# Rework of the modulation dot products on the Vector engine: bias folded into the reduction, waits between reductions dropped, unused context stream skipped

A Trainium2 kernel in raw Bass, reviewed for correctness before it was run.

## The reference

~~~python
import jax, jax.numpy as jnp
from jax import lax
import numpy as np
D_MODEL = 1024
BATCH = 1
SEQ = 512
DEPTH = 2
GRID_W = 64
CTX_LEN = 256
MIX_WIDTH = D_MODEL
RET_WIDTH = MIX_WIDTH // 2
RET_HEADS = 8
RET_HEAD_DIM = RET_WIDTH // RET_HEADS
FOURIER_WIDTH = MIX_WIDTH // 4
FOURIER_GROUPS = 4
CONV_WIDTH = MIX_WIDTH // 4
CONV_GROUPS = 4
CHUNK = 128
ROPE_BASE = 10000.0
FFN_HIDDEN = ((8 * D_MODEL // 3 + 127) // 128) * 128
EPS = 1e-6
Q0 = 0
K0 = Q0 + RET_WIDTH
V0 = K0 + RET_WIDTH
G0 = V0 + RET_WIDTH
F0 = G0 + RET_WIDTH
CB0 = F0 + FOURIER_WIDTH
CC0 = CB0 + CONV_WIDTH
CH0 = CC0 + CONV_WIDTH
IN_WIDTH = CH0 + CONV_WIDTH
kernel_name = 'hybrid_retention_fourier_shortconv_dit'
def rmsnorm(x, g=None):
    xf = x.astype(jnp.float32)
    y = xf * lax.rsqrt(jnp.mean(xf * xf, axis=-1, keepdims=True) + EPS)
    if g is not None:
        y = y * g.astype(jnp.float32)
    return y.astype(x.dtype)
def dwconv3(x, w):
    xp = jnp.pad(x, ((0, 0), (1, 1), (0, 0)))
    return xp[:, :-2] * w[0] + xp[:, 1:-1] * w[1] + xp[:, 2:] * w[2]
def axial_rope(T):
    rows = T // GRID_W
    row = jnp.repeat(jnp.arange(rows, dtype=jnp.float32), GRID_W)
    col = jnp.tile(jnp.arange(GRID_W, dtype=jnp.float32), rows)
    n_freq = RET_HEAD_DIM // 4
    freq = ROPE_BASE ** (-jnp.arange(n_freq, dtype=jnp.float32) / n_freq)
    ang = jnp.concatenate([row[:, None] * freq, col[:, None] * freq], axis=-1)
    return jnp.cos(ang)[None, :, None, :], jnp.sin(ang)[None, :, None, :]
def apply_rope(t, cos, sin):
    half = t.shape[-1] // 2
    t1, t2 = t[..., :half], t[..., half:]
    return jnp.concatenate([t1 * cos - t2 * sin, t1 * sin + t2 * cos], axis=-1)
def _to_chunks(t):
    B, T, H, d = t.shape
    return t.reshape(B, T // CHUNK, CHUNK, H, d)
def _state_decay(log_decay):
    i = jnp.arange(CHUNK, dtype=jnp.float32)
    zeta = jnp.exp(log_decay[:, None] * (CHUNK - 1.0 - i))
    return zeta, jnp.exp(log_decay * CHUNK)
def _chunk_states(kc, vc, log_decay, init):
    zeta, chunk_decay = _state_decay(log_decay)
    u = jnp.einsum('bnjhd,hj,bnjhe->nbhde', kc, zeta, vc)
    def step(state, u_n):
        return chunk_decay[None, :, None, None] * state + u_n, state
    final, prev = lax.scan(step, init, u)
    return prev, final
def retention_scan(q, k, v, log_decay, init):
    B, T, H, d = q.shape
    i = jnp.arange(CHUNK, dtype=jnp.float32)
    diff = i[:, None] - i[None, :]
    intra = jnp.where(diff >= 0, jnp.exp(log_decay[:, None, None] * jnp.maximum(diff, 0.0)), 0.0)
    xi = jnp.exp(log_decay[:, None] * (i + 1.0))
    qc, kc, vc = _to_chunks(q), _to_chunks(k), _to_chunks(v)
    scores = jnp.einsum('bnihd,bnjhd->bnhij', qc, kc) * intra
    o_intra = jnp.einsum('bnhij,bnjhe->bnihe', scores, vc)
    prev, final = _chunk_states(kc, vc, log_decay, init)
    o_cross = jnp.einsum('bnihd,hi,nbhde->bnihe', qc, xi, prev)
    return (o_intra + o_cross).reshape(B, T, H, d), final
def fourier_mix(f):
    B, T, Cf = f.shape
    fg = f.astype(jnp.float32).reshape(B, T, FOURIER_GROUPS, Cf // FOURIER_GROUPS)
    out = jnp.fft.fft2(fg, axes=(1, 3), norm='ortho').real
    return out.reshape(B, T, Cf).astype(f.dtype)
def _heads(a, B, T):
    return a.astype(jnp.float32).reshape(B, T, RET_HEADS, RET_HEAD_DIM)
def token_mixers(p, log_decay_f, log_decay_b, init_f, init_b, conv_w, rope):
    B, T, _ = p.shape
    q = _heads(p[..., Q0:K0], B, T)
    k = _heads(p[..., K0:V0], B, T) * RET_HEAD_DIM ** -0.5
    v = _heads(p[..., V0:G0], B, T)
    if rope is not None:
        cos, sin = rope
        q = apply_rope(q, cos, sin)
        k = apply_rope(k, cos, sin)
    o_f, s_f = retention_scan(q, k, v, log_decay_f, init_f)
    o_b, s_b = retention_scan(q[:, ::-1], k[:, ::-1], v[:, ::-1], log_decay_b, init_b)
    o = o_f + o_b[:, ::-1]
    o = o * lax.rsqrt(jnp.mean(o * o, axis=-1, keepdims=True) + EPS)
    ret = o.reshape(B, T, RET_WIDTH).astype(p.dtype) * jax.nn.silu(p[..., G0:F0])
    four = fourier_mix(p[..., F0:CB0])
    conv = p[..., CB0:CC0] * dwconv3(p[..., CC0:CH0] * p[..., CH0:IN_WIDTH], conv_w)
    return jnp.concatenate([ret, four, conv], axis=-1), s_f, s_b
def conv_ffn(h, w_up, w_conv, w_down):
    u = dwconv3(h @ w_up, w_conv)
    val, gate = jnp.split(u, 2, axis=-1)
    return (val * jax.nn.silu(gate)) @ w_down
def setup_inputs(seed: int = 0) -> dict:
    key = jax.random.key(seed)
    ks = jax.random.split(key, 14)
    f32 = jnp.float32
    def nrm(k, shape, scale):
        return jax.random.normal(k, shape, f32) * scale
    base = np.log(2.0 ** (5.0 + np.arange(RET_HEADS)) - 1.0).astype(np.float32)
    return {
        'x': nrm(ks[0], (BATCH, SEQ, D_MODEL), 1.0),
        'c': nrm(ks[1], (BATCH, D_MODEL), 1.0),
        'ctx': nrm(ks[2], (BATCH, CTX_LEN, D_MODEL), 1.0),
        'c_ctx': nrm(ks[3], (D_MODEL,), 1.0),
        'w_mod': nrm(ks[4], (DEPTH, D_MODEL, 6 * D_MODEL), D_MODEL ** -0.5),
        'b_mod': nrm(ks[5], (DEPTH, 6 * D_MODEL), 0.02),
        'w_in': nrm(ks[6], (DEPTH, D_MODEL, IN_WIDTH), D_MODEL ** -0.5),
        'ret_decay_logit': jnp.asarray(base) + nrm(ks[7], (DEPTH, 2, RET_HEADS), 0.1),
        'mix_conv_w': nrm(ks[8], (DEPTH, 3, CONV_WIDTH), 3 ** -0.5),
        'w_out': nrm(ks[9], (DEPTH, MIX_WIDTH, D_MODEL), MIX_WIDTH ** -0.5),
        'ffn_w_up': nrm(ks[10], (DEPTH, D_MODEL, 2 * FFN_HIDDEN), D_MODEL ** -0.5),
        'ffn_conv_w': nrm(ks[11], (DEPTH, 3, 2 * FFN_HIDDEN), 3 ** -0.5),
        'ffn_w_down': nrm(ks[12], (DEPTH, FFN_HIDDEN, D_MODEL), FFN_HIDDEN ** -0.5),
        'final_norm_g': 1.0 + nrm(ks[13], (D_MODEL,), 0.05),
    }
def reference(x, c, ctx, c_ctx, w_mod, b_mod, w_in, ret_decay_logit, mix_conv_w, w_out,
              ffn_w_up, ffn_conv_w, ffn_w_down, final_norm_g):
    B, T, _ = x.shape
    Bc, Lc, _ = ctx.shape
    rope = axial_rope(T)
    zero_state = jnp.zeros((Bc, RET_HEADS, RET_HEAD_DIM, RET_HEAD_DIM), jnp.float32)
    silu_c = jax.nn.silu(c)
    silu_cc = jax.nn.silu(c_ctx)
    for l in range(DEPTH):
        last = l == DEPTH - 1
        sh1, sc1, g1, sh2, sc2, g2 = jnp.split((silu_c @ w_mod[l] + b_mod[l])[:, None, :], 6, axis=-1)
        csh1, csc1, cg1, csh2, csc2, cg2 = jnp.split(silu_cc @ w_mod[l] + b_mod[l], 6)
        log_decay = jax.nn.log_sigmoid(ret_decay_logit[l].astype(jnp.float32))
        hc = rmsnorm(ctx) * (1 + csc1) + csh1
        if last:
            kv = hc @ w_in[l][:, K0:G0]
            kc = _heads(kv[..., :RET_WIDTH], Bc, Lc) * RET_HEAD_DIM ** -0.5
            vc = _heads(kv[..., RET_WIDTH:], Bc, Lc)
            st_f = _chunk_states(_to_chunks(kc), _to_chunks(vc), log_decay[0], zero_state)[1]
            st_b = _chunk_states(_to_chunks(kc[:, ::-1]), _to_chunks(vc[:, ::-1]), log_decay[1], zero_state)[1]
        else:
            y_c, st_f, st_b = token_mixers(hc @ w_in[l], log_decay[0], log_decay[1],
                                           zero_state, zero_state, mix_conv_w[l], None)
        hx = rmsnorm(x) * (1 + sc1) + sh1
        y_x, _, _ = token_mixers(hx @ w_in[l], log_decay[0], log_decay[1],
                                 st_f, st_b, mix_conv_w[l], rope)
        x = x + g1 * (y_x @ w_out[l])
        x = x + g2 * conv_ffn(rmsnorm(x) * (1 + sc2) + sh2, ffn_w_up[l], ffn_conv_w[l], ffn_w_down[l])
        if not last:
            ctx = ctx + cg1 * (y_c @ w_out[l])
            ctx = ctx + cg2 * conv_ffn(rmsnorm(ctx) * (1 + csc2) + csh2, ffn_w_up[l], ffn_conv_w[l], ffn_w_down[l])
    return rmsnorm(x, final_norm_g)
_drawn_inputs = setup_inputs
def setup_inputs(seed=0):
    import zlib
    import numpy as np
    out = dict(_drawn_inputs(seed))
    spreads = {}
    factors = {}
    for name, (base, spread) in spreads.items():
        noise = np.random.default_rng([zlib.crc32(name.encode()), seed]).standard_normal(out[name].shape)
        drawn = base * np.exp(spread * noise) if base else spread * noise
        out[name] = __import__('jax').numpy.asarray(drawn.astype(out[name].dtype))
    for name, factor in factors.items():
        out[name] = (out[name] * factor).astype(out[name].dtype)
    return out
~~~

## The kernel before

This version passed the check below.

Parts that the change does not touch are left out, as marked.

~~~python
import concourse.bass as bass
from concourse import mybir
from concourse.alu_op_type import AluOpType as ALU
import numpy as np
P = 128
T, C = 512, 256
TC = T + C
D = 1024
KB = D // P
DEPTH = 2
H, HD = 8, 64
HB = H * HD // P
CH = 128
NLC, NCC = T // CH, C // CH
FB = 256 // P
FG = 64
HID = 2816
NHB = HID // P
GROUPS = [8, 7, 7]
HALF = TC // 2
BANK = 512
EPS = 1e-6
GRID_W = 64
ROPE_BASE = 10000.0
SH1, SC1, G1, SH2, SC2, G2 = range(6)
START_SLOTS = 6
CG = 32
def start_place(b):
    return b if b < START_SLOTS else b - START_SLOTS + 2
Y_ORDER = [6, 7, 0, 1, 2, 3, 4, 5]
NLF = NLC // 2
# ... lines 32 to 47 left out
PLAN = stream_plan()
K_SLABS, V_SLABS, Q_SLABS = [0, 1, 2, 4], [3, 5, 7, 9], [6, 8, 10, 11]
# ... lines 50 to 65 left out
MOD_ORDER = ([(0, k, b) for k in (SC1, SH1, G1, SH2, SC2, G2) for b in range(KB)]
             + [(1, k, b) for k in (SC1, SH1, G1, SH2, SC2, G2) for b in range(KB)])
MOD_START = 2 * KB
NORMS = ["n2_0", "n1_1", "n2_1", "final"]
def group_tokens(a, b):
    return (b - a) // (P // CG)
def norm_parts(name):
    return [(0, 0, T), (1, T, TC)] if name in NORMS[:2] else [(0, 0, C), (0, C, T)]
POOL_LOWS = ([5, 6, 7], [1, 3, 5])
POOL_LOWS_ALL = sum(len(ks) for ks in POOL_LOWS)
HIGH_LAG, LOW_LAG = 1, 6
SUMS_BEHIND, ROOTS_BEHIND = (0, 3), (0, 7)
NT = 5
def pool_lows_before(name, part, k):
    return POOL_LOWS_ALL * NORMS.index(name) + part * len(POOL_LOWS[0]) + len([j for j in POOL_LOWS[part] if j < k])
def low_ready(norms, pool_low, name, part, k):
    if k in POOL_LOWS[part]:
        return pool_low, pool_lows_before(name, part, k) + 1
    first = part * (KB - len(POOL_LOWS[0]))
    return norms[name]["h_ready"], first + len([j for j in range(k + 1) if j not in POOL_LOWS[part]])
MODS_UNIT = [2, 2, 2, 2, 4, 4, 0, 0]
MODS_SLAB = {2: 2, 6: 2, 7: 2, 9: 2, 10: 2, 11: 2, 12: 2, 13: 2}
MODS_KVQ = sum(MODS_UNIT)
MODS_FIRST_OUT = [2, 2, 2, 2]
MODS_LAST = 2
MODS_AT = {PLAN[0, "up", g] + 2 * i + 1: 1 for g in (0, 1) for i in range(GROUPS[g])}
MODS_AT.update({PLAN[0, "up", 2] + 2 * i + 1: 1 for i in range(0, GROUPS[2], 2)})
MODS_AT.update({PLAN[0, "down", g] + j: n for g, pair in ((0, (2, 1)), (1, (2, 1)), (2, (2, 1)))
                for j in range(KB - 2 * (g == 2)) for n in (pair[j % 2],)})
EARLY_LOWS = KB - FB
VALUES_EARLY = 2
KEYS_EARLY = 4
MIXER_LEAD = KB
MIXER_TAIL = 4
STATE_SHARE = 2
MOD_KIND = [SC1, SH1, G1, SH2, SC2, G2]
def mod_col(l, kind, b=0):
    return (l * 6 + MOD_KIND.index(kind)) * KB + b
def retention_plan(l):
    c0, c1 = NLC, NLC + 1
    items = [("state", (c0, None, 4), (c1, None, 4)), ("state", (c1, 4, 0), (c0, 4, 3))]
    if l == 0:
        items += [("chunk", c0, T, slice(HD, P), 4), ("chunk", c1, T + CH, slice(0, HD), 4)]
    pairs = [("state", (c, c, c + 1), (NLC - 1 - c, NLC - 1 - c, NLC - 2 - c)) for c in range(NLC - 1)]
    chunk = [("chunk", c, c * CH, slice(0, P), c) for c in range(NLC)]
    return items + [pairs[0], pairs[1], chunk[1], pairs[2], chunk[2], chunk[0], chunk[3]]
def states_ready(n):
    return 2 * n - 1 if n else 0
def query_directions(rows):
    return [d for d in range(2) if rows.start <= HD * d < rows.stop]
def mixer_plan(l):
    order = retention_plan(l)
    chunks = [item for item in order if item[0] == "chunk"]
    steps, n = [], 0
    for item in order:
        if item[0] == "state":
            steps.append([item])
            continue
        if n == 0:
            steps.append([("scores",) + item[1:]])
        steps.append([("out",) + item[1:]])
        n += 1
        steps.append(([("scores",) + chunks[n][1:]] if n < len(chunks) else []) + [("sums",) + item[1:]])
        steps.append([("roots",) + item[1:]])
    tiles = [("tile", phase, j, k) for phase, n in (("cch", 2 * FB), ("cbf", 2 * FB), ("g", HB))
             for j in range(n) for k in range(KB)]
    plan, used = tiles[:MIXER_LEAD], MIXER_LEAD
    spread, shares = len(tiles) - MIXER_LEAD - MIXER_TAIL, [STATE_SHARE if s[0][0] == "state" else 1 for s in steps]
    for n, step in enumerate(steps):
        upto = MIXER_LEAD + spread * sum(shares[:n + 1]) // sum(shares)
        plan += tiles[used:upto] + step
        used = upto
    half = MIXER_TAIL // 2
    return plan + tiles[used:used + half] + [("channels", 0), ("channels", 1)] + tiles[used + half:]
def build_program(nc, io):
    fp32, f32r = mybir.dt.float32, mybir.dt.float32r
    ACT = mybir.ActivationFunctionType
    top = [(nc.sbuf_base + 63) // 64 * 64]
    def at(name, shape, offset, dt=fp32):
        return nc.alloc_sbuf_tensor_at(name, shape, dt, offset=offset)
    def new(name, shape, dt=fp32):
        t = at(name, shape, top[0], dt)
        top[0] += (int(np.prod(shape[1:])) * 4 + 31) // 32 * 32
        return t
    x = new("x", [P, KB, TC])
    h_hi = new("h_hi", [P, KB, TC], f32r)
    h_lo = new("h_lo", [P, KB, TC], f32r)
    raw = [new(f"raw{i}", [P, 8 * P]) for i in range(2)]
    w_hi = [new(f"w_hi{i}", [P, 8 * P], f32r) for i in range(2)]
    w_lo = [new(f"w_lo{i}", [P, 8 * P], f32r) for i in range(2)]
    mask = new("mask", [P, 2, 4, CH])
    xi = new("xi", [P, 2, HB, CH])
    rope_cos = new("rope_cos", [P, T])
    rope_sin = new("rope_sin", [P, T])
    chan = new("chan", [P, 2 * P])
    ident_small = new("ident_small", [P, P + 172])
    ident, small = ident_small[:, 0:P], ident_small[:, P:P + 12]
    head_sum, head_row = ident_small[:, P + 12:P + 12 + CG], ident_small[:, P + 44:P + 172]
    eps = new("eps", [P, 1])
    ones = new("ones", [P, 1])
    root_probe = new("root_probe", [P, 1])
    n_mod = len(MOD_ORDER)
    modv = new("modv", [P, 2, n_mod])
    mod_acc = new("mod_acc", [P, 2, 2])
    vec_w = {"bmod": n_mod, "ffnw": DEPTH * 2 * NHB * 3, "mixw": DEPTH * FB * 3, "fng": KB, "logit": DEPTH * 24}
    vec_at, n = {}, 0
    for k, v in vec_w.items():
        vec_at[k] = n
        n += v
    vecs = new("vecs", [P, n])
    ld = new("ld", [P, DEPTH * 24])
    ldt = new("ldt", [P, 3, DEPTH * 24])
    zeta = new("zeta", [P, 2, H])
    cdec = new("cdec", [P, H])
    mid = new("mid", [P, FB])
    roots = new("roots", [P, 2, CH])
    both_roots = roots[:, :, :].rearrange("p a b -> p (a b)")
    ct = new("ct", [P, TC])
    work = top[0]
    assert work + 92160 <= nc.sbuf_usable_end, (work + 92160, nc.sbuf_usable_end)
    Y = at("Y", [P, KB, TC], work)
    kT = at("kT", [P, HB, TC], work + 24576)
    ktok = at("ktok", [P, NLC + NCC, 4 * P], work + 36864)
    vtok = at("vtok", [P, NLC + NCC, 4 * P], work + 49152)
    z = at("z", [P, FB, TC], work + 61440)
    spare = at("spare", [P, D], work + 12288)
    state = at("state", [P, NLC + 1, H, HD], work + 67584)
    St = at("St", [P, 2, 4, CH], work + 79872)
    osq = at("osq", [P, HB, CH], work + 86016)
    vz_late = [at("vz0", [P, H, HD], work + 77824), at("vz1", [P, H, HD], work + 83968)]
    vz_early = [at(f"vz_early{i}", [P, H, HD], work + 16384 + 2048 * i) for i in range(4)]
    qxi = at("qxi", [P, 2, HB, CH], work + 88064)
    c_b = at("c_b", [P, 2, D], work + 67584)
    mod_slot = [at(f"mod_slot{i}", [P, D], work + 75776 + 4096 * i) for i in range(2)]
    rot = [at(f"rot{i}", [P, T], work + 83968 + 2048 * i) for i in range(2)]
    eb = at("eb", [P, 2, 4, CH], work + 88064)
    G_hi = at("G_hi", [P, NLC, 4 * P], work + 24576, f32r)
# ... lines 203 to 218 left out
    pair = [nc.alloc_psum_tensor(f"pair{i}", [P, 1024], fp32) for i in range(2)]
    aux_all = nc.alloc_psum_tensor("aux", [P, 2048], fp32)
# ... lines 221 to 229 left out
    V_ORDER = [0, 1, 4, 5, 2, 3]
# ... lines 231 to 243 left out
    sem = nc.alloc_semaphore
    def vec(name, i):
        return vecs[:, vec_at[name] + i:vec_at[name] + i + 1]
    def vec_dyn(name, i):
        return vecs[:, bass.ds(i + vec_at[name], 1)]
    def mod(l, st, kind, b):
        i = mod_col(l, kind, b)
        return modv[:, st, i:i + 1]
# ... lines 252 to 271 left out
    S = []
# ... lines 273 to 294 left out
    with block:
        @block.sync
        def _(sp):
# ... lines 298 to 304 left out
            def load_mods(m, n):
                for j in range(m, m + n):
                    if j >= 2:
                        sp.wait_ge(mod_used, j - 1)
                    sp.dma_start(mod_slot[j % 2][:, :], io["mods"][j, :, :]).then_inc(mod_loaded[j % 2], 16)
            def load_x(j):
                sp.dma_start(x[:, 2 * j:2 * j + 2, :], io["x"][:, 2 * j:2 * j + 2, :]).then_inc(x_loaded[j], 16)
# ... lines 312 to 329 left out
            for s in range(2, 3 * HB + 2):
                sp.wait_ge(split, 4 * (s - 1))
                load_slab(s, s % 2)
                if s == 2:
                    for i, name in enumerate(("c", "c_ctx")):
                        sp.dma_start(c_b[:, i, :], io[name].to_broadcast([P, D])).then_inc(c_loaded, 16)
                load_mods(m, MODS_SLAB.get(s, 0))
                m += MODS_SLAB.get(s, 0)
# ... lines 338 to 357 left out
            for s in range(PLAN[0, "up", 0] + 2, PLAN[1, "kvq"] + 2):
# ... lines 359 to 361 left out
                m += MODS_AT.get(s - 2, 0)
            def swap(src, slab, unit):
                p = unit % 2
                sp.wait_ge(*drained_by(slab))
                if unit >= 2:
                    sp.wait_ge(S[1]["roped"], unit - 1)
# ... lines 368 to 427 left out
        def _(act):
# ... lines 429 to 435 left out
            def decays(l):
# ... lines 437 to 441 left out
                for d, dst in ((0, mask), (1, eb)):
                    for hh in range(H):
                        nc.scalar.activation(dst[:, hh % 2, hh // 2, :], expo[:, 2 * d, :], ACT.Exp,
                                             scale=ld[:, o + 8 * d + hh:o + 8 * d + hh + 1]).then_inc(s["decay_exp"], 1)
                for d in range(2):
                    for b in range(HB):
# ... lines 448 to 450 left out
                    nc.scalar.activation(zeta[:, d, :], ld[:, o + 8 * d:o + 8 * d + 8], ACT.Exp,
                                         scale=small[:, 2 + d:3 + d]).then_inc(s["decay_exp"], 1)
                for d in range(2):
                    r = slice(HD * d, HD * d + HD)
# ... lines 455 to 461 left out
            def norm(name, ncol, l, sh, x_ready):
# ... lines 463 to 477 left out
                for k in range(KB):
                    for st, a, b in cols:
                        act.wait_ge(s["nt_ready"], len(cols) * k + st + 1)
                        nc.scalar.activation(h_hi[:, k, a:b], nt[k % 2][:, a:b], ACT.Identity,
                                             bias=mod(l, st, sh, k)).then_inc(s["hi_ready"], 1)
                    if k == 0:
                        move_start_rows(1)
                    if k + 2 < KB:
                        move_start_rows(k + 2)
            def norm_in_parts(name, first, sh, x_ready):
# ... lines 488 to 494 left out
                def root(part):
                    w = group_tokens(*parts[part][1:])
                    act.wait_ge(s["sums_done"], at_ + part + 1)
                    nc.scalar.activation(roots[:, part, 0:w], aux(3)[:, part * P:part * P + w], ACT.Sqrt,
                                         bias=eps[:, 0:1], scale=1.0 / D).then_inc(s["rs_ready"], 1)
                def high(part, k):
                    st, a, b = parts[part]
# ... lines 502 to 504 left out
                    if k in POOL_LOWS[part]:
                        nc.scalar.activation(made, made, ACT.Identity, bias=mod(l, st, sh, k)).then_inc(shifted, 1)
                        act.wait_ge(shifted, pool_lows_before(name, part, k) + 1)
                        nc.scalar.activation(h_hi[:, k, a:b], made, ACT.Copy).then_inc(s["hi_ready"], 1)
# ... lines 509 to 536 left out
            def x_after(first_slab, ctx):
                def ready(k):
                    act.wait_ge(*drained_by(first_slab + k))
                    if ctx is not None:
                        act.wait_ge(ctx[0], ctx[1] + k + 1)
                return ready
            for l in range(DEPTH):
# ... lines 544 to 548 left out
                else:
                    norm_in_parts("n1_1", PLAN[0, "down", 2], SH1, x_after(PLAN[0, "down", 2], (S[0]["x2_ctx"], 2 * KB)))
                def copy_out(slab, dst, ncol):
                    p = slab % 2
                    act.wait_ge(done, slab + 1)
                    by_stream = l == 1 and slab < PLAN[1, "kvq"] + 2
                    nc.scalar.activation(dst if by_stream else halves(dst, ncol),
                                         pair[p][:, 0:ncol] if by_stream else in_halves(p, ncol), ACT.Copy)\
                        .then_inc(drained[p], 1)
                def swap(src, slab, unit):
                    p = unit % 2
                    act.wait_ge(*drained_by(slab))
                    if unit >= 2:
                        act.wait_ge(s["roped"], unit - 1)
# ... lines 563 to 578 left out
                for j in range(HB):
                    copy_out(k_slab(l, j), kT[:, j, :], TC)
                    if l == 0 and j == 0:
                        act.wait_ge(ld_ready, 1)
                        nc.scalar.activation(ldt[:, 0, :], ldt[:, 1, :], ACT.Exp, scale=-1.0).then_inc(ld_ready, 1)
                    if l == 0:
                        swap(kT[:, j, 0:T], k_slab(l, j), j)
                    if l == 0 and j == 1:
                        act.wait_ge(c_loaded, 32)
                        nc.scalar.activation(c_b[:, :, :], c_b[:, :, :], ACT.Silu).then_inc(c_ready, 1)
                    if j == (1 if l else 2):
                        decays(l)
# ... lines 591 to 599 left out
                def gate(j):
                    slab, p = PLAN[l, "g"] + j, j % 2
                    act.wait_ge(done, slab + 1)
                    if j >= 2:
                        act.wait_ge(s["y_ready"], j - 1)
# ... lines 605 to 631 left out
                if l == 0:
                    act.wait_ge(s["o_ready"], n)
                    for i, name in enumerate(("c", "c_ctx")):
                        act.dma_start(c_b[:, i, :], io[name].to_broadcast([P, D])).then_inc(c_loaded, 16)
                    act.dma_start(expo[:, :, :].rearrange("p a b -> p (a b)"), tab[:, 2 * T:2 * T + 6 * CH])\
                        .then_inc(consts_loaded, 16)
# ... lines 638 to 655 left out
                if l == 0:
                    act.wait_ge(c_loaded, 64)
                    nc.scalar.activation(c_b[:, :, :], c_b[:, :, :], ACT.Silu).then_inc(c_ready, 1)
                norm_in_parts(f"n2_{l}", PLAN[l, "out"], SH2,
                              x_after(PLAN[l, "out"], (s["x1_ctx"], 0) if l == 0 else None))
                u = 0
                for g, n in enumerate(GROUPS):
                    s0 = PLAN[l, "up", g]
                    def hidden(i, first):
                        by_stream = l == 0 and first
                        def made(p):
                            return pair[p][:, 0:nlat] if by_stream else in_halves(p, nlat)
                        def kept(t):
                            return t[:, 0:nlat] if by_stream else halves(t[:, 0:nlat], nlat)
                        act.wait_ge(done, s0 + 1 + 2 * i)
                        if not first:
                            act.wait_ge(s["hid_ready"], u + i)
                        w = (l * 2 * NHB + u) * 3 + 1 + 3 * i
                        nc.scalar.activation(kept(tv), made(0), ACT.Copy, scale=vec_dyn("ffnw", w))\
                            .then_inc(s["tv_ready"], 1)
                        act.wait_ge(done, s0 + 2 + 2 * i)
                        nc.scalar.activation(kept(tg), made(1), ACT.Copy,
                                             scale=vec_dyn("ffnw", w + 3 * NHB)).then_inc(s["tg_ready"], 1)
                        act.wait_ge(drained[1], pair_uses(s0) + 1 + i)
                        nc.scalar.activation(tg[:, 0:nlat], tg[:, 0:nlat], ACT.Silu).then_inc(s["silu_ready"], 1)
                        act.wait_ge(s["p_ready"], u + 1 + i)
                        nc.scalar.activation(hid_hi[:, i, 0:nlat], tv[:, 0:nlat], ACT.Copy)\
                            .then_inc(s["hid_hi_ready"], 1)
                    hidden(0, u == 0)
                    with act.Fori(1, n) as i:
                        hidden(i, False)
                    u += n
            norm_in_parts("final", PLAN[1, "down", 2], None, x_after(PLAN[1, "down", 2], None))
        @block.vector
        def _(dve):
            steps = [0]
            def chain(ins, base=None):
                steps[0] += 1
                ins.then_inc(dve_chain, 1)
                dve.wait_ge(dve_chain, steps[0] if base is None else base + steps[0])
            def mod_dots(slab, col, acc, used, scratch=aux01):
                for st in range(2):
                    chain(nc.vector.tensor_tensor_reduce(out=scratch[:, :], in0=slab, in1=c_b[:, st, :], scale=1.0,
                                                         scalar=0.0, op0=ALU.mult, op1=ALU.add,
                                                         accum_out=mod_acc[:, acc, st:st + 1]), mod_dots.base)
                nc.vector.tensor_tensor(modv[:, :, bass.ds(col, 1)], mod_acc[:, acc, :].unsqueeze(2),
                                        vec_dyn("bmod", col).unsqueeze(1).to_broadcast([P, 2, 1]), ALU.add)\
                    .then_inc(used, 1)
            mod_dots.base = None
            def ring_mods(m, n, scratch=aux01):
                for j in range(m, m + n):
                    dve.wait_ge(mod_loaded[j % 2], 16 * (j // 2 + 1))
                    mod_dots(mod_slot[j % 2][:, :], MOD_START + j, j % 2, mod_used, scratch)
            def one_plus(l, kind, ready):
                c = mod_col(l, kind)
                nc.vector.tensor_scalar(modv[:, :, c:c + KB], modv[:, :, c:c + KB], 1.0, None, ALU.add).then_inc(ready, 1)
            dve.wait_ge(fills, 2)
            def log_decays():
                lg = vecs[:, vec_at["logit"]:vec_at["logit"] + DEPTH * 24]
                ya, yb, yc = ldt[:, 0, :], ldt[:, 1, :], ldt[:, 2, :]
                chain(nc.vector.tensor_scalar(yb, lg, -1.0, None, ALU.mult))
                nc.vector.tensor_tensor(yb, yb, lg, ALU.max).then_inc(ld_ready, 1)
                dve.wait_ge(ld_ready, 2)
                chain(nc.vector.tensor_scalar(yb, ya, 2.0, None, ALU.add))
                chain(nc.vector.reciprocal(yb, yb))
                chain(nc.vector.tensor_tensor(ya, ya, yb, ALU.mult))
                chain(nc.vector.tensor_tensor(yb, ya, ya, ALU.mult))
                chain(nc.vector.tensor_scalar(yc, yb, 1.0 / 17, None, ALU.mult))
                for k in range(15, 1, -2):
                    chain(nc.vector.scalar_tensor_tensor(yc, yc, 1.0 / k, yb, ALU.add, ALU.mult))
                chain(nc.vector.scalar_tensor_tensor(yc, yc, 1.0, ya, ALU.add, ALU.mult))
                chain(nc.vector.tensor_scalar(yb, lg, 0.0, None, ALU.min))
                nc.vector.scalar_tensor_tensor(ld[:, :], yc, -2.0, yb, ALU.mult, ALU.add).then_inc(ld_ready, 1)
            def decays(l):
                s = S[l]
                dve.wait_ge(s["decay_exp"], 28)
                for p in range(2):
                    chain(nc.vector.tensor_tensor(mask[:, p, :, :], mask[:, p, :, :],
                                                  expo[:, 1:2, :].to_broadcast([P, 4, CH]), ALU.mult))
                    chain(nc.vector.tensor_tensor(eb[:, p, :, :], eb[:, p, :, :],
                                                  expo[:, 3:4, :].to_broadcast([P, 4, CH]), ALU.mult))
                    chain(nc.vector.tensor_tensor(mask[:, p, :, :], mask[:, p, :, :], eb[:, p, :, :], ALU.add))
                nc.vector.tensor_scalar(zeta[:, :, :], zeta[:, :, :], HD ** -0.5, None, ALU.mult)\
                    .then_inc(s["decay_ready"], 1)
                dve.wait_ge(s["decay_ready"], 1)
            def add_square(name, ncol, p, k):
                s = norms[name]
                dve.wait_ge(s["sq_ready"], k + 1)
                if type(k) is not int or k > 1:
# ... lines 745 to 747 left out
            def norm(name, ncol, l, sc, sh):
# ... lines 749 to 764 left out
                def first_mods(b):
                    dve.wait_ge(start_turned, b + 1)
                    for kind, one in ((0, 1.0), (1, 0.0)):
                        i = kind * KB + b
                        nc.vector.scalar_tensor_tensor(
                            modv[:, :, i:i + 1], aux(1)[:, 4 * b + 2 * kind:4 * b + 2 * kind + 2].unsqueeze(2), one,
                            vecs[:, vec_at["bmod"] + i:vec_at["bmod"] + i + 1].unsqueeze(1).to_broadcast([P, 2, 1]),
                            ALU.add, ALU.add).then_inc(start_ready, 1)
                    dve.wait_ge(start_ready, 2 * b + 2)
                def scale(k):
                    if name == "n1_0":
                        first_mods(k)
                    for st, a, b in cols:
                        if k == 0:
                            dve.wait_ge(s["rbc_ready"], st + 1)
                        nc.vector.scalar_tensor_tensor(nt[k % 2][:, a:b], aux23[:, a:b], mod(l, st, sc, k),
                                                       x[:, k, a:b], ALU.mult, ALU.mult).then_inc(s["nt_ready"], 1)
# ... lines 782 to 786 left out
                def low(k):
                    for st, a, b in cols:
                        dve.wait_ge(s["hi_ready"], len(cols) * k + st + 1)
                        nc.vector.scalar_tensor_tensor(h_lo[:, k, a:b], nt[k % 2][:, a:b], mod(l, st, sh, k),
                                                       h_hi[:, k, a:b].bitcast(fp32), ALU.add, ALU.subtract)\
# ... lines 792 to 797 left out
            def norm_in_parts(name, first, kind, sc, sh, mods=None, mods_in=None):
# ... lines 799 to 803 left out
                def update(k, part, ins_sem):
                    st, a, b = parts[part]
                    nc.vector.scalar_tensor_tensor(x[:, k, a:b], pair[k % 2][:, a:b], mod(lx, st, kind, k), x[:, k, a:b],
                                                   ALU.mult, ALU.add).then_inc(ins_sem, 1)
                def add_part(k, part, n):
                    _, a, b = parts[part]
                    dve.wait_ge(s["sq_ready"], n)
                    dve.wait_ge(s["sq_added"], KB - 3 + part)
                    nc.vector.tensor_tensor(sq_sum[:, a:b], sq_sum[:, a:b], sq[k % 2][:, a:b], ALU.add)\
                        .then_inc(s["sq_added"], 1)
                def invert(part):
                    w = group_tokens(*parts[part][1:])
                    dve.wait_ge(s["rs_ready"], at_ + part + 1)
                    nc.vector.reciprocal(roots[:, part, 0:w], roots[:, part, 0:w]).then_inc(s["rinv_ready"], 1)
                def scale(part, k):
                    st, a, b = parts[part]
                    if k == 0:
                        dve.wait_ge(s["rbc_ready"], at_ + part + 1)
                    n = KB * part + k
                    if n >= NT:
                        dve.wait_ge(*low_ready(norms, pool_low, name, (n - NT) // KB, (n - NT) % KB))
                    nc.vector.scalar_tensor_tensor(nt_ring[n % NT][:, a:b], aux(2 + part)[:, 0:b - a], mod(l, st, sc, k),
                                                   x[:, k, a:b], ALU.mult, ALU.mult).then_inc(s["nt_ready"], 1)
                def low(part, k):
                    st, a, b = parts[part]
                    dve.wait_ge(s["hi_ready"], KB * part + k + 1)
                    nc.vector.scalar_tensor_tensor(h_lo[:, k, a:b], nt_ring[(KB * part + k) % NT][:, a:b], mod(l, st, sh, k),
                                                   h_hi[:, k, a:b].bitcast(fp32), ALU.add, ALU.subtract)\
                        .then_inc(s["h_ready"], 1)
                def finish(part, k):
                    _, a, b = parts[part]
                    if k == 0:
                        dve.wait_ge(s["rbc_ready"], at_ + part + 1)
                    nc.vector.scalar_tensor_tensor(fin[:, k, a:b], aux(2 + part)[:, 0:b - a], vec("fng", k), x[:, k, a:b],
                                                   ALU.mult, ALU.mult).then_inc(out_ready, 1)
                for k in (KB - 2, KB - 1):
                    if mods is not None:
                        dve.wait_ge(mod_loaded[k % 2], 16 * ((mods + k) // 2 + 1))
                        mod_dots(mod_slot[k % 2][:, :], MOD_START + mods + k, k % 2, mod_used)
                    if k == KB - 2:
                        add_square(name, ncol, (k - 1) % 2, k - 1)
                    dve.wait_ge(part_done, at_ + k - (KB - 3))
                    update(k, 0, part_added)
                add_part(KB - 2, 0, KB - 1)
                if mods_in is not None:
                    mods_in()
                dve.wait_ge(done, first + KB - 1)
                update(KB - 2, 1, drained[0])
                add_part(KB - 2, 1, KB + 1)
                invert(0)
                if sc is None:
                    finish(0, 0)
                else:
                    for k in range(3):
                        scale(0, k)
                dve.wait_ge(done, first + KB)
                update(KB - 1, 1, drained[1])
                if sc is None:
                    for k in range(1, 5):
                        finish(0, k)
                    invert(1)
                    for k in range(5, KB):
                        finish(0, k)
                    for k in range(KB):
                        finish(1, k)
                    return
                lows = [[k for k in range(KB) if k not in POOL_LOWS[part]] for part in range(2)]
                for k in (3, None, 4, 5, None, 6, None, 7):
                    if k is None:
                        low(0, lows[0].pop(0))
                    else:
                        scale(0, k)
# ... lines 876 to 886 left out
            for l in range(DEPTH):
# ... lines 888 to 892 left out
                def rope(buf, unit):
# ... lines 894 to 896 left out
                    chain(nc.vector.tensor_tensor(buf, buf, rope_cos[:, :], ALU.mult))
                    nc.vector.tensor_tensor(buf, buf, rot[p][:, :], ALU.add).then_inc(s["roped"], 1)
                if l == 0:
                    log_decays()
                for j in range(HB):
# ... lines 902 to 914 left out
                    elif j == 1:
                        dve.wait_ge(mod_used, m)
                for j in range(HB - 2):
                    rope(Y[:, j, 0:T], HB + j)
# ... lines 919 to 941 left out
                if l == 0:
                    dve.wait_ge(mod_used, m)
                pairs = [item for item in retention_plan(l) if item[0] == "state"]
                def scaled_values(n):
# ... lines 946 to 977 left out
                for item in mixer_plan(l):
                    if item[0] == "tile":
                        _, phase, j, k = item
                        if k == KB - 1 and phase == "cch" and j % 2:
                            slab, b = PLAN[l, "cch"] + j, j // 2
                            dve.wait_ge(*drained_by(slab - 1))
                            dve.wait_ge(done, slab + 1)
                            nc.vector.tensor_tensor(halves(z[:, b, 0:nlat], nlat), in_halves(1, nlat), halves(z[:, b, 0:nlat], nlat),
                                                    ALU.mult)\
# ... lines 987 to 996 left out
                    if item[0] == "state":
                        n_state += 1
                        dve.wait_ge(s["u_done"], n_state)
                        U = aux(3).rearrange("p (h e) -> p h e", h=H)
# ... lines 1001 to 1072 left out
                for b in range(FB):
                    nc.vector.scalar_tensor_tensor(
                        Y[:, 4 + b, 0:T].rearrange("p (t s) -> p t s", s=2),
                        small[:, 4:6].unsqueeze(1).to_broadcast([P, T // 2, 2]), mid[:, b:b + 1],
                        aux(2 + b).rearrange("p (t s) -> p t s", s=2), ALU.mult, ALU.add).then_inc(s["four_ready"], 1)
                if l == 0:
                    dve.wait_ge(done, PLAN[l, "dft"] + NLF + NCC)
# ... lines 1080 to 1082 left out
                for n in range(EARLY_LOWS, KB):
                    output_lo(n)
                def residual(first, kind, ctx_ready, ctx_before=0, m=None, counts=None, name=None):
                    c0 = mod_col(l, kind)
                    for p in range(2):
# ... lines 1088 to 1090 left out
                    def two_blocks(i):
                        for p in range(2):
# ... lines 1093 to 1098 left out
                            for st, a0, a1 in reversed(cols):
                                for a, b, at_ in pieces(a0, a1, nlat):
                                    ins = nc.vector.scalar_tensor_tensor(
                                        x[:, 2 * i + p, a:b], pair[p][:, at_:at_ + b - a],
                                        modv[:, st, bass.ds(2 * i + (c0 + p), 1)], x[:, 2 * i + p, a:b], ALU.mult, ALU.add)
                                ins.then_inc(drained[p] if st == 0 else ctx_ready, 1)
                    pairs = KB // 2 - 1 if name else KB // 2
                    if counts:
# ... lines 1107 to 1117 left out
                def second_scales():
                    dve.wait_ge(mod_used, m + sum(MODS_FIRST_OUT))
                    one_plus(0, SC2, mods_ready)
                    dve.wait_ge(mods_ready, 1)
# ... lines 1122 to 1125 left out
                for g, n in enumerate(GROUPS):
                    s0 = PLAN[l, "up", g]
                    def hidden_block(i, base, by_stream):
                        def outer_taps(t, p, w):
                            ops = []
# ... lines 1131 to 1173 left out
                def next_scales():
                    dve.wait_ge(mod_used, m)
                    one_plus(1, SC1, mods_ready)
                    one_plus(1, SC2, mods_ready)
# ... lines 1178 to 1183 left out
        def _(pe):
# ... lines 1185 to 1194 left out
            def begin(p, s, uses):
                pe.wait_ge(split, 4 * s + 2)
                if uses is not None:
                    pe.wait_ge(drained[p], uses)
            def tile(p, s, n, order, hi, lo, cols, ready):
                k = order[n]
                if n == 4:
# ... lines 1202 to 1210 left out
                if n == len(order) - 1:
                    ins.then_inc(done, 1)
            def slab(p, s, uses, order, *rest):
                begin(p, s, uses)
                for n in range(len(order)):
# ... lines 1216 to 1218 left out
            def last_late(n, others):
                return ([(0, k) for k in range(n - 1)] + [(1, k) for k in range(others)] + [(0, n - 1)]
                        + [(1, k) for k in range(others, n)])
            def high_weights_first(s, order, hi, lo, cols, ready):
                pe.wait_ge(split, 4 * s + 1)
                pe.wait_ge(drained[0], pair_uses(s))
                for kind, blocks in ((0, range(4)), (2, range(2)), (1, range(4)), (2, range(2, 4))):
                    if kind == 1:
                        pe.wait_ge(split, 4 * s + 2)
                    for n in blocks:
                        if kind != 1:
                            pe.wait_ge(*ready(n)[kind // 2])
                        wt, xt = ((w_hi, hi), (w_lo, hi), (w_hi, lo))[kind]
                        for a, b in cols:
# ... lines 1233 to 1235 left out
                ins.then_inc(half_done[0], 1)
            def first_pair(first, order, hi, lo, cols, ready, turns, high_first=False):
                uses = pair_uses(first) or None
                if high_first:
# ... lines 1240 to 1271 left out
            def sum_squares(name, k):
# ... lines 1273 to 1281 left out
                ins.then_inc(s["sq_summed"] if k < KB - 1 else s["sums_done"], 1)
            def part_tile(p, s, n, order, hi, lo, name, part, ready, halves_=(0, 1, 2)):
                k = order[n]
                _, a, b = norm_parts(name)[part]
# ... lines 1286 to 1321 left out
            def part_roots(name, part):
# ... lines 1323 to 1326 left out
                spread(aux(2 + part), roots[:, part, 0:w], w).then_inc(s["rbc_ready"], 1)
            def slabs_into_norm(first, order, hi, lo, cols, ready, name, free, turns=None):
                rest = (order, hi, lo, cols, ready)
                first_pair(first, *rest, turns or last_late(len(order), 5 if name in NORMS[:2] else 4), turns is not None)
# ... lines 1331 to 1615 left out
def tables():
# ... lines 1617 to 1622 left out
    row, colm = np.repeat(np.arange(rows), GRID_W), np.tile(np.arange(GRID_W), rows)
    ang = np.concatenate([row[:, None] * freq, colm[:, None] * freq], axis=-1).T
    parts.append(np.tile(np.cos(ang), (4, 1)))
    parts.append(np.tile(np.concatenate([-np.sin(ang), np.sin(ang)]), (2, 1)))
    scale = HD ** -0.5
    parts += [np.maximum(diff, 0), (diff >= 0) * scale, np.maximum(-diff, 0), (diff <= 0) * scale]
    parts += [np.tile(i + 1, (P, 1)), np.tile(CH - i, (P, 1))]
# ... lines 1630 to 1655 left out
def kernel(x, c, ctx, c_ctx, w_mod, b_mod, w_in, ret_decay_logit, mix_conv_w, w_out, ffn_w_up, ffn_conv_w,
# ... lines 1657 to 1708 left out
    io = {k[3:]: nc.dram_tensor(k, v.shape, mybir.dt.from_np(v.dtype), kind="ExternalInput").ap()
          for k, v in arrays.items()}
    io["out"] = nc.dram_tensor("out", (KB, P, T), mybir.dt.float32, kind="ExternalOutput").ap()
# ... lines 1712 to 1716 left out
~~~

## The change

Each modulation column is a dot product of a weight slab with silu(c), plus a bias. The change passes the bias as the starting value of `tensor_tensor_reduce` and lets `accum_out` write straight into `modv`, so the separate bias add, the `mod_acc` staging tile and the waits between reductions disappear. `mod_streams` also skips the context stream for the columns of the last layer from G1 on, because the context is no longer updated there. The aim is fewer Vector instructions and fewer waits per column.

~~~diff
--- before.py
+++ after.py
@@ -100,8 +100,10 @@
 STATE_SHARE = 2
 MOD_KIND = [SC1, SH1, G1, SH2, SC2, G2]
 def mod_col(l, kind, b=0):
     return (l * 6 + MOD_KIND.index(kind)) * KB + b
+def mod_streams(col):
+    return 1 if col >= mod_col(DEPTH - 1, G1) else 2
 def retention_plan(l):
     c0, c1 = NLC, NLC + 1
     items = [("state", (c0, None, 4), (c1, None, 4)), ("state", (c1, 4, 0), (c0, 4, 3))]
     if l == 0:
@@ -165,9 +167,8 @@
     ones = new("ones", [P, 1])
     root_probe = new("root_probe", [P, 1])
     n_mod = len(MOD_ORDER)
     modv = new("modv", [P, 2, n_mod])
-    mod_acc = new("mod_acc", [P, 2, 2])
     vec_w = {"bmod": n_mod, "ffnw": DEPTH * 2 * NHB * 3, "mixw": DEPTH * FB * 3, "fng": KB, "logit": DEPTH * 24}
     vec_at, n = {}, 0
     for k, v in vec_w.items():
         vec_at[k] = n
@@ -692,24 +693,21 @@
             def chain(ins, base=None):
                 steps[0] += 1
                 ins.then_inc(dve_chain, 1)
                 dve.wait_ge(dve_chain, steps[0] if base is None else base + steps[0])
-            def mod_dots(slab, col, acc, used, scratch=aux01):
-                for st in range(2):
-                    chain(nc.vector.tensor_tensor_reduce(out=scratch[:, :], in0=slab, in1=c_b[:, st, :], scale=1.0,
-                                                         scalar=0.0, op0=ALU.mult, op1=ALU.add,
-                                                         accum_out=mod_acc[:, acc, st:st + 1]), mod_dots.base)
-                nc.vector.tensor_tensor(modv[:, :, bass.ds(col, 1)], mod_acc[:, acc, :].unsqueeze(2),
-                                        vec_dyn("bmod", col).unsqueeze(1).to_broadcast([P, 2, 1]), ALU.add)\
-                    .then_inc(used, 1)
-            mod_dots.base = None
+            def mod_dots(slab, col, used, scratch=aux01):
+                for st in range(mod_streams(col)):
+                    ins = nc.vector.tensor_tensor_reduce(out=scratch[:, :], in0=slab, in1=c_b[:, st, :], scale=1.0,
+                                                         scalar=vec("bmod", col), op0=ALU.mult, op1=ALU.add,
+                                                         accum_out=modv[:, st, col:col + 1])
+                ins.then_inc(used, 1)
             def ring_mods(m, n, scratch=aux01):
                 for j in range(m, m + n):
                     dve.wait_ge(mod_loaded[j % 2], 16 * (j // 2 + 1))
-                    mod_dots(mod_slot[j % 2][:, :], MOD_START + j, j % 2, mod_used, scratch)
+                    mod_dots(mod_slot[j % 2][:, :], MOD_START + j, mod_used, scratch)
             def one_plus(l, kind, ready):
-                c = mod_col(l, kind)
-                nc.vector.tensor_scalar(modv[:, :, c:c + KB], modv[:, :, c:c + KB], 1.0, None, ALU.add).then_inc(ready, 1)
+                c, n = mod_col(l, kind), mod_streams(mod_col(l, kind))
+                nc.vector.tensor_scalar(modv[:, 0:n, c:c + KB], modv[:, 0:n, c:c + KB], 1.0, None, ALU.add).then_inc(ready, 1)
             dve.wait_ge(fills, 2)
             def log_decays():
                 lg = vecs[:, vec_at["logit"]:vec_at["logit"] + DEPTH * 24]
                 ya, yb, yc = ldt[:, 0, :], ldt[:, 1, :], ldt[:, 2, :]
@@ -838,9 +836,9 @@
                                                    ALU.mult, ALU.mult).then_inc(out_ready, 1)
                 for k in (KB - 2, KB - 1):
                     if mods is not None:
                         dve.wait_ge(mod_loaded[k % 2], 16 * ((mods + k) // 2 + 1))
-                        mod_dots(mod_slot[k % 2][:, :], MOD_START + mods + k, k % 2, mod_used)
+                        mod_dots(mod_slot[k % 2][:, :], MOD_START + mods + k, mod_used)
                     if k == KB - 2:
                         add_square(name, ncol, (k - 1) % 2, k - 1)
                     dve.wait_ge(part_done, at_ + k - (KB - 3))
                     update(k, 0, part_added)
~~~

## The check

The check is the build for the chip, then a run in the instruction-level simulator with its race detector on. The run must end, and the outputs must be finite and agree with the reference within bounds. The ways it can end:

A. it passes
B. a data race: two accesses to the same memory (SBUF, PSUM or DRAM) that nothing orders, a PSUM bank conflict among them
C. a semaphore race: a wait that different increments can meet, or an increment or clear that is not ordered with a wait and can change what the wait sees
D. deadlock or hang: instructions wait on each other for ever, whether the build finds the cycle, the simulator stops, or the run times out
E. NaN or inf turns up in an output or on the way
F. wrong values: finite, but they differ from the reference by more than the check allows
G. a read of memory that was never written or still holds another tile's data, or an access out of bounds
H. the build refuses the kernel: no space, an operand or instruction that the hardware rules do not allow, or a check of the builder such as low-precision accumulation
I. the chip stops the program with an error

## The review, before the run

**Shared scratch (least trusted place).** Both reductions of a column write all of `scratch[:, :]`, normally `aux01`. The next column writes it again. Before, `chain` made the engine wait after every reduction; now nothing waits between stream 0 and stream 1.
- Between columns, the two-slot ring gives partial order. SP loads slot j after `sp.wait_ge(mod_used, j - 1)`, so the `mod_loaded` wait for column j proves column j-2 complete. It does not cover column j-1.
- What remains is write-after-write on one engine, into bytes that no instruction reads as data. The Trainium skill's PSUM page describes the VectorE queue as strict FIFO. The hazard that its VectorE page measures without a semaphore is read-after-write, which this is not.
- PE also rewrites the same PSUM words in accumulation without waits, so some same-engine write order must be accepted. No line shown proves that the detector extends this to VectorE. The old code chained both reductions and alternated `mod_acc`, which points to caution about same-engine hazards.

**Completion signal.** Only the last reduction carries `then_inc(used, 1)`, so stream 0 relies on in-order completion. `residual` already depends on this: several `scalar_tensor_tensor` pieces are issued and only the final `ins` increments `drained[p]`. Reuse of `mod_slot` by SP and readers of `modv[:, 0, col]` are covered the same way.

**Counts.** `mod_used` still rises once per column with one stream or two, so `sp.wait_ge(mod_used, j - 1)` and `dve.wait_ge(mod_used, m)` keep their numbers. `dve_chain` loses the increments, but `steps[0]` loses exactly the same ones. No deadlock follows.

**Readers of modv.** `second_scales` and `next_scales` wait on `mod_used` before `one_plus`, and `mods_ready` still signals afterwards. The G1 columns of layer 0 are behind the `dve.wait_ge(mod_used, m)` before the mixer. The G2 columns of layer 0 are made during the first up group; the ring's j-2 rule and later columns put them before the down residual. `accum_out` is written by the instruction that increments or, for stream 0 of a two-stream column, by the reduction just before it on the same engine, so the signal is not early.

**Skipped stream.** `mod_col(1, G1)` is (6 + 2) * 8 = 64. Columns 64 to 95 are G1, SH2, SC2 and G2 of layer 1.
- `norm_parts` gives stream 1 only to `n2_0` and `n1_1`. The update in `n1_1` uses layer 0's G2, columns 40 to 47, which keep both streams. Its scale and shift use columns 48 to 63, also both.
- `one_plus(1, SC2)` starts at 80 and now touches `modv[:, 0:1, ...]`, so it does not read the unwritten half. `one_plus(1, SC1)` at 48 and `one_plus(0, SC2)` at 32 keep two streams.
- No unwritten read was found in the code shown.

**Indices.** `modv[:, st, col:col + 1]` and `vec("bmod", col)` need a Python integer. Both callers shown pass one: `MOD_START + j` and `MOD_START + mods + k`. No call with the old argument order is visible. `mod_dots.base` was always `None` in the code shown.

**Operand form.** `scalar` changes from an immediate 0.0 to a `[P, 1]` fp32 operand. The skill's VectorE page allows such per-partition scalars in general, and `vecs` is fp32. Whether this builder call accepts one beside an immediate `scale` is a small risk. If `scalar` were applied per element instead of as the starting value, the result would be off by 1023 biases.

**Numerics.** Adding the bias first rather than last changes only fp32 rounding.

**Space.** Removing `mod_acc` only lowers `work`, and the size assertion gets easier.

Chances: A 0.56, B 0.26, C 0.01, D 0.02, E 0.01, F 0.04, G 0.02, H 0.07, I 0.01.

Forecast: A.

## The result

The version failed with a data race.

~~~text
RaceCondition: Single-core race (core 0)
WRITE(spare_81) without proper synchronization with prior op WRITE(spare_81) which is DVE instruction #75, but this WRITE is only synchronized with DVE instructions through #73.
Prior Instruction I-3702 : DVE TENSOR_TENSOR_REDUCE wait:S[mod_loaded0]>=16 out=[dt.float32@spare_81_set:[[1024, 128], [1, 1024]], dt.float32@modv_67_set+16:[[192, 128], [1, 1]]] in=[dt.float32@mod_slot0_93_set:[[1024, 128], [1, 1024]], dt.float32@c_b_92_set:[[2048, 128], [1, 1024]], dt.float32@vecs_68_set+16:[[428, 128], [1, 1]], 1] isa_opcode=174 verify=True op_name=TENSOR_TENSOR_REDUCE rd1_en=True subdim=0 shape=CustomDveShape.TTSS imm2=0.0 row=1 perf_max=0 stateful=False 
Current Instruction I-3703 : DVE TENSOR_TENSOR_REDUCE out=[dt.float32@spare_81_set:[[1024, 128], [1, 1024]], dt.float32@modv_67_set+112:[[192, 128], [1, 1]]] in=[dt.float32@mod_slot0_93_set:[[1024, 128], [1, 1024]], dt.float32@c_b_92_set+1024:[[2048, 128], [1, 1024]], dt.float32@vecs_68_set+16:[[428, 128], [1, 1]], 1] isa_opcode=174 verify=True op_name=TENSOR_TENSOR_REDUCE rd1_en=True subdim=0 shape=CustomDveShape.TTSS imm2=0.0 row=1 perf_max=0 stateful=False 
~~~

## The repair

A later version passed the same check. Against the failing version:

~~~diff
--- before.py
+++ after.py
@@ -688,28 +688,33 @@
                     u += n
             norm_in_parts("final", PLAN[1, "down", 2], None, x_after(PLAN[1, "down", 2], None))
         @block.vector
         def _(dve):
             steps = [0]
             def chain(ins, base=None):
                 steps[0] += 1
                 ins.then_inc(dve_chain, 1)
                 dve.wait_ge(dve_chain, steps[0] if base is None else base + steps[0])
-            def mod_dots(slab, col, used, scratch=aux01):
+            def mod_dots(j, slab, scratch=aux01):
+                col = MOD_START + j
+                if j:
+                    dve.wait_ge(mod_used, j)
                 for st in range(mod_streams(col)):
                     ins = nc.vector.tensor_tensor_reduce(out=scratch[:, :], in0=slab, in1=c_b[:, st, :], scale=1.0,
                                                          scalar=vec("bmod", col), op0=ALU.mult, op1=ALU.add,
                                                          accum_out=modv[:, st, col:col + 1])
-                ins.then_inc(used, 1)
+                    if st < mod_streams(col) - 1:
+                        chain(ins)
+                ins.then_inc(mod_used, 1)
             def ring_mods(m, n, scratch=aux01):
                 for j in range(m, m + n):
                     dve.wait_ge(mod_loaded[j % 2], 16 * (j // 2 + 1))
-                    mod_dots(mod_slot[j % 2][:, :], MOD_START + j, mod_used, scratch)
+                    mod_dots(j, mod_slot[j % 2][:, :], scratch)
             def one_plus(l, kind, ready):
                 c, n = mod_col(l, kind), mod_streams(mod_col(l, kind))
                 nc.vector.tensor_scalar(modv[:, 0:n, c:c + KB], modv[:, 0:n, c:c + KB], 1.0, None, ALU.add).then_inc(ready, 1)
             dve.wait_ge(fills, 2)
             def log_decays():
                 lg = vecs[:, vec_at["logit"]:vec_at["logit"] + DEPTH * 24]
                 ya, yb, yc = ldt[:, 0, :], ldt[:, 1, :], ldt[:, 2, :]
                 chain(nc.vector.tensor_scalar(yb, lg, -1.0, None, ALU.mult))
                 nc.vector.tensor_tensor(yb, yb, lg, ALU.max).then_inc(ld_ready, 1)
@@ -831,19 +836,19 @@
                 def finish(part, k):
                     _, a, b = parts[part]
                     if k == 0:
                         dve.wait_ge(s["rbc_ready"], at_ + part + 1)
                     nc.vector.scalar_tensor_tensor(fin[:, k, a:b], aux(2 + part)[:, 0:b - a], vec("fng", k), x[:, k, a:b],
                                                    ALU.mult, ALU.mult).then_inc(out_ready, 1)
                 for k in (KB - 2, KB - 1):
                     if mods is not None:
                         dve.wait_ge(mod_loaded[k % 2], 16 * ((mods + k) // 2 + 1))
-                        mod_dots(mod_slot[k % 2][:, :], MOD_START + mods + k, mod_used)
+                        mod_dots(mods + k, mod_slot[k % 2][:, :])
                     if k == KB - 2:
                         add_square(name, ncol, (k - 1) % 2, k - 1)
                     dve.wait_ge(part_done, at_ + k - (KB - 3))
                     update(k, 0, part_added)
                 add_part(KB - 2, 0, KB - 1)
                 if mods_in is not None:
                     mods_in()
                 dve.wait_ge(done, first + KB - 1)
                 update(KB - 2, 1, drained[0])
~~~

## Which parts matter

Each of these was run through the same check:

- only the part of the repair at lines 702 to 702 (from `ins.then_inc(used, 1)`) of the failing version: failed with a data race, as before

## Why

**The fault.** `mod_dots` issues one `tensor_tensor_reduce` per stream. Each writes its elementwise product to the same `out=scratch[:, :]`. The version before wrapped every reduction in `chain(...)`, which increments `dve_chain` and makes the Vector engine wait for that count. The change removed `chain`, so nothing in `mod_dots` orders one write of `scratch` against the next.

**How the message arises.** The prior instruction waits on `S[mod_loaded0]>=16`. That is `16 * (j // 2 + 1)` for j = 0, on slot 0. Its second output is `modv_67_set+16`, which is stream 0, column `MOD_START + 0` = 16. The current instruction writes `modv_67_set+112`. A stream of `modv` is 96 columns, so 96 + 16 = 112 is stream 1 of the same column, and it carries no wait.

The accumulator outputs are therefore disjoint. Both reductions write all 1024 columns of `spare_81`, the scratch used by this call. The Vector engine's own waits reached only its instruction #73 while the earlier write is #75, so the checker reports a write after write. This is the first column of the ring and its first pair of streams.

**A second gap.** The last reduction of a column increments `mod_used`, but in `mod_dots` and `ring_mods` as printed the Vector engine does not wait for that before the next column. Column j waits on `mod_loaded[j % 2]`. SP issues that load after `sp.wait_ge(mod_used, j - 1)`, which proves that column j-2 has finished and says nothing of column j-1. Column 1's load has no `mod_used` wait at all. So where columns j-1 and j use the same scratch and no other wait falls between them, the last write of column j-1 and the first write of column j are unordered too. For the single-stream columns, 64 and up, this is the only gap inside `mod_dots`.

**What the repair does.**
- `if st < mod_streams(col) - 1: chain(ins)` waits between the two streams. It closes the reported pair.
- `if j: dve.wait_ge(mod_used, j)` waits for the previous column. One increment per column makes the count j exactly when columns 0 to j-1 are done. The awaited increments come from earlier instructions of the same queue, so the wait can be met.

The part run decides that the first is not enough. Line 702 replaced alone, which brings in the `chain` between streams, still failed with a data race. Its message is not printed; by the code, the pair left open is the one between columns. The wait on `mod_used` without the `chain` was not run. It would leave the reported pair as it was.

Passing `j` in place of `col`, and dropping the `used` argument, only makes the column number available for the new wait. The bias as `scalar`, `accum_out` into `modv`, the `mod_streams` skip and the loss of `mod_acc` all stay in the version that passes, so they are not the fault.

**Cure or silence.** The repair adds real ordering through semaphores rather than hiding the access. The ordered bytes are throwaway products: no line printed reads `scratch` after `mod_dots` writes it before something else overwrites it.

**Not settled.** The evidence does not show which pair failed in the part run. It also does not show whether separate scratch tiles per stream and column parity would pass; that is not run.

## On a chip

No harm on a chip is shown: the two writes collide only in scratch products that no printed line reads, and the sums go to separate elements of `modv`. The skill's VectorE page measures stale data for a same-engine read after write without a semaphore and gives no such measurement for a write after write, while its PSUM page calls the queue strict FIFO. This rests on the code and on those pages, not on a chip run.

## The review in hindsight

The review named the cause and chose another letter. It put `scratch` first, saw that "nothing waits between stream 0 and stream 1", and worked out that the ring "does not cover column j-1". Both gaps are the ones the repair closes.

The step that went wrong is the weight put on "PE also rewrites the same PSUM words in accumulation without waits, so some same-engine write order must be accepted". The review itself noted that "No line shown proves that the detector extends this to VectorE", yet it forecast a pass: an allowance for accumulating matmuls and the strict FIFO queue were leaned on for Vector writes.

The code pointed the other way. In the version before, stream 0 and stream 1 wrote different `mod_acc` columns, and the later `chain` count covered the earlier one for the bias add. The wait after stream 0 therefore had no use in `mod_dots` except ordering `scratch`. Likewise `scale` waits on `low_ready`, which for most blocks is `h_ready`, a semaphore that the Vector engine's own `low` increments, before it reuses `nt_ring`. That a same-engine signal covers earlier instructions, as in `residual`, answers a different question: those pieces write disjoint bytes.

The counts, the skipped stream, the scalar operand and the numerics were judged rightly.

## What to carry to other kernels

When a change removes waits between instructions of one engine, list every output of each instruction, including throwaway ones, and look for overlap with the outputs and the inputs of the others. Here the race detector refused two Vector writes of the same bytes with no wait between them, though no printed line reads those bytes. Check the gap inside a loop trip and the gap between trips separately: here, closing the first alone still failed. From the third trip on, the load wait of this two-slot ring proves that the trips up to two back have finished; it says nothing of the trip just before.
